# Transformer encoder layer with differential attention and a Strassen-style MLP

A Trainium2 kernel in Tile, and a series of changes to it. Each change is traced through the code, then its result is given.

The kernel runs one encoder layer over 1,280 tokens: input projections, two kinds of attention head, an output projection, a squared-ReLU MLP, a gated embedding step and a final norm. Large matmuls split each operand into a float32r high part and a low remainder and accumulate three products in PSUM on TensorE, while ScalarE and VectorE evacuate, and they and GpSimd split and normalise. The MLP's first product is built from seven block products, listed in `O1`, over column halves of 384 and 256. Named single-buffer slots (`H`, `L`, `W`, `Q`, `T`) are handed from one phase to the next, and a loop over `side` interleaves the output projection with the norms, transposes and first weight splits. Semaphores and slot waits are derived from the tile accesses; the conditions on `steps`, `normed` and `op_done` fix the order in which the code claims each slot.

## The inputs

The reference program's inputs, by name, type and shape:

~~~text
x_prompt: float32 [1, 1024, 1024]
x_sample: float32 [1, 256, 1024]
p_prompt: float32 [1, 1, 1024, 256]
p_sample: float32 [1, 1, 256, 256]
w_in: float32 [1, 1024, 2304]
g_mix: float32 [1, 1024]
lambda_q1: float32 [1, 64]
lambda_k1: float32 [1, 64]
lambda_q2: float32 [1, 64]
lambda_k2: float32 [1, 64]
g_subln: float32 [1, 128]
g_qnorm: float32 [1, 64]
g_knorm: float32 [1, 64]
w_out: float32 [1, 1024, 1024]
g_mlp: float32 [1, 1024]
w_ff1: float32 [1, 1024, 4096]
w_ff2: float32 [1, 4096, 1024]
g_ple: float32 [1, 1024]
w_ple_gate: float32 [1, 1024, 1024]
w_ple_proj: float32 [1, 256, 1024]
g_final: float32 [1024]
~~~

## The kernel

This version passes the check below. Parts that the changes do not touch are left out, as marked.

~~~python
import collections
import contextlib
import functools
import itertools
from contextlib import ExitStack
import numpy as np
import concourse.bass as bass
import concourse.tile as tile
from concourse import mybir
from concourse.masks import make_identity
from concourse._compat import with_exitstack
F32 = mybir.dt.float32
F32R = mybir.dt.float32r
F16 = mybir.dt.float16
AF = mybir.ActivationFunctionType
ALU = mybir.AluOpType
AX = mybir.AxisListType
PSUM = bass.MemoryType.PSUM
DRAM = bass.MemoryType.DRAM
P = 128
D = 1024
KD = D // P
NP_TOK = 1024
NS_TOK = 256
T = NP_TOK + NS_TOK
NT = T // P
DFF = 4096
PLE = 256
SEGS = ((0, NP_TOK), (NP_TOK, NS_TOK))
TCH = ((0, 512), (512, 512), (1024, 256))
DISTW = 1920
DIST0 = 896
LAM_INIT = 0.2
SLOPES = [2.0 ** (-2.0 * (h + 1)) for h in range(4)]
def f(ap):
    return ap.bitcast(F32)
@with_exitstack
def encoder_kernel(ctx: ExitStack, tc: tile.TileContext, x, xT, pT, w_in, w_out, w_ff1, w_ff2, w_gate, w_proj,
                   g_mix, g_mlp, g_ple, g_subln, g_final, g_qn, g_kn, lams, rope, dist, y):
    nc = tc.nc
    pp2 = []
    LEAD = {4: 2000., 5: 2000., 6: 2000.}
    PRE = 14000
    Y = (2,0,0)
    QM = 0
    AW = (-7, -6, -5, -4)
    BW = (-6, -4)
    AVD = 2
    PHB = 4
    PLB = 4
    PB = 6
    QTB = 3
    WPB = 3
    OWV = ()
    TLAG = 1
    W1B = 7
    HNX = (1, 4)
    TRP = 4
    FIRST = ((1, 6), (6, 6), (7, 6), (5, 8))
    NBX = (1,)
    HCP = 3
    W1S = 3
    NBB = 6
    NTB = 2
    QB = 6
    W2B = 3
    W2R = 3
    ARB = 6
    AOB = 3
    LDA = 2
    LC = 500.0
    RATIO = 0.43
    V, S, G, PE = nc.vector, nc.scalar, nc.gpsimd, nc.tensor
    dma = nc.sync.dma_start
    chain = []
    def load(*args):
        with tc.issue_after(chain[-1].ins) if chain else contextlib.nullcontext():
            chain[:] = [dma(*args)]
        return chain[0]
    def pool(name, bufs=1, side=None, space=None, stack=None):
        kw = dict(name=name, bufs=bufs, reuse_waits="tile")
        if side:
            kw["side"] = side
        if space:
            kw["space"] = space
        return (stack or ctx).enter_context(tc.tile_pool(**kw))
    cp = pool("const", side="left")
    dp = ctx.enter_context(tc.tile_pool(name="dram", bufs=1, space=DRAM))
    qd = [dp.tile([2, P, T], F32, name=f"qd{i}") for i in range(8)]
    kd = [dp.tile([2, P, T], F32, name=f"kd{i}") for i in range(5)]
    vad = [dp.tile([T, 2, P], F32, name=f"vad{i}") for i in range(4)]
    vbd = [dp.tile([T, P], F32, name=f"vbd{i}") for i in range(2)]
    md = [dp.tile([P, 4, 2, T], F32, name=f"md{i}") for i in range(2)]
    MD = {ch: md[ch // 2 % 2][:, ch % 2 + ch // 4 * 2] for ch in range(8)}
    nc.scalar.preload_act_table_set("natural_log_exp_and_others")
    ident = cp.tile([P, P], F32, name="ident")
    make_identity(nc, ident)
    mean_m = cp.tile([P, P], F32, name="mean_m")
    V.memset(mean_m, 1.0 / P)
    eps_t = cp.tile([P, 1], F32, name="eps_t")
    V.memset(eps_t, 1e-5)
    def col(name, src, n):
        t = cp.tile([P, n], F32, name=name)
        load(t, src)
        return t
    gmix = cp.tile([P, KD], F32, name="gmix")
    neglam = cp.tile([P, 1], F32, name="neglam")
    def rsqrt(dst, src, scale, eps, tp, n, tag):
        vv = tp.tile([P, n], F32, tag=f"{tag}v", name=f"{tag}v")
        uu = tp.tile([P, n], F32, tag=f"{tag}u", name=f"{tag}u")
        V.tensor_scalar(vv, src, scale, eps, op0=ALU.mult, op1=ALU.add)
        S.activation(uu, vv, AF.Ln)
        S.activation(dst, uu, AF.Exp, scale=-0.5)
        if n == 1:
            S.activation(uu, dst, AF.Copy, scale=-0.5)
            V.scalar_tensor_tensor(vv, dst, dst, vv, op0=ALU.mult, op1=ALU.mult)
            V.scalar_tensor_tensor(dst, vv, -3.0, uu, op0=ALU.add, op1=ALU.mult)
            return
        V.tensor_tensor(uu, dst, dst, op=ALU.mult)
        V.tensor_tensor(uu, uu, vv, op=ALU.mult)
        V.tensor_scalar(uu, uu, -0.5, 1.5, op0=ALU.mult, op1=ALU.add)
        V.tensor_tensor(dst, dst, uu, op=ALU.mult)
    rstd1 = cp.tile([P, NT], F32, name="rstd1")
    def split3(ps, pairs, start=True, stop=True):
        n = len(pairs)
        for i, (a, b) in enumerate(pairs):
            PE.matmul(ps, a, b, start=start and i == 0, stop=stop and i == n - 1)
    w_dma = []
    WHB = 10
    RAWB = 6
    def load_w(src, cols, n, rawp, wp, tag, lo_eng, between={}, dma=dma):
# ... lines 132 to 135 left out
        for kk in range(KD // kn):
            if kk in between:
                between[kk]()
            raw = rawp.tile([P, kn, n], F32, tag="raw", name=f"raw{tag}", bufs=RAWB if n == 256 else 2)
            w_dma[:] = [dma(raw, src[kk * kn * P:(kk + 1) * kn * P, c0:c0 + n].rearrange("(k p) c -> p k c", p=P))]
            a = wp.tile([P, kn, n], F32R, tag="wh", name=f"wh{tag}", **kw)
            b = wp.tile([P, kn, n], F32R, tag="wl", name=f"wl{tag}", **kw)
# ... lines 143 to 152 left out
    xh = xp.tile([P, KD, T], F32R, name="xh")
    xl = xp.tile([P, KD, T], F32R, name="xl")
    R = xp.tile([P, T], F32, name="R")
# ... lines 156 to 159 left out
    def pj(name):
        return ppj.tile([P, 512], F32, tag="pj", name=name)
    def weave(main, side, ratio, stop=False):
# ... lines 163 to 175 left out
        if side is not None:
            drain(side)
    def drain(gen):
        for _ in gen:
            pass
    def mm_gen(ps, pairs, step=6):
        n = len(pairs)
        for i, (a, b) in enumerate(pairs):
            PE.matmul(ps, a, b, start=i == 0, stop=i == n - 1)
            if i % step == step - 1:
                yield step * ps.free_size() * 0.422
        if n % step:
            yield (n % step) * ps.free_size() * 0.422
    def load_x(t0, n, ks=KD, k1=0, kn=4, dma=dma, tag="xr"):
        for k0 in range(k1, k1 + ks, kn):
            xr = bp.tile([P, kn, n], F32, tag=tag, name="xr", bufs=2)
# ... lines 192 to 198 left out
    def stats_x(t0, n, dma=dma):
        for t in range(t0 // P, (t0 + n) // P):
            xt = bp.tile([P, D], F32, tag="xt", name="xt", bufs=2)
            dma(xt, x[t * P:(t + 1) * P, :])
            S.activation(xt, xt, AF.Square, accum_out=ss1[:, t:t + 1])
        t0, t1 = t0 // P, (t0 + n) // P
        rsqrt(rstd1[:, t0:t1], ss1[:, t0:t1], 1.0 / D, 1e-6, bp, t1 - t0, "r1")
    def tok_pairs(w, t):
        wh, wl = w
        c = slice(t * P, (t + 1) * P)
        pr = []
        for k in range(KD):
            pr += [(xh[:, k, c], wh[k]), (xh[:, k, c], wl[k]), (xl[:, k, c], wh[k])]
        return pr
    ss1 = bp.tile([P, NT], F32, name="ss1", bufs=1)
    cs = bp.tile([P, 2, NT, 64], F32, name="cs", bufs=1)
    rc, rs = cs[:, 0], cs[:, 1]
    gq = bp.tile([P, 64], F32, name="gq", bufs=1)
    gk = bp.tile([P, 64], F32, name="gk", bufs=1)
    def norm_rope(ps, t, nh, g):
        r1 = rstd1[:, t:t + 1]
        sq = bp.tile([P, 4, 64], F32, tag="sq", name="sq")
        zg = bp.tile([P, 4, 64], F32, tag="zg", name="zg")
# ... lines 222 to 225 left out
        ss = bp.tile([P, 4], F32, tag="ss", name="ss")
        V.tensor_reduce(out=ss[:, :nh], in_=sq[:, :nh], axis=AX.X, op=ALU.add)
        rr = bp.tile([P, 4], F32, tag="rr", name="rr")
        rsqrt(rr[:, :nh], ss[:, :nh], 1.0 / 64, 1e-6, bp, nh, f"rq{nh}")
        a = bp.tile([P, 4, 64], F32, tag="ra", name="ra")
        b = bp.tile([P, 4, 64], F32, tag="rb", name="rb")
# ... lines 232 to 239 left out
        o = bp.tile([P, 4, 64], F32, tag="ro", name="ro", bufs=3)
        V.tensor_tensor(o[:, :nh], a[:, :nh], rr[:, :nh, None].to_broadcast([P, nh, 64]), op=ALU.mult)
        return o.rearrange("p h d -> p (h d)")
    def b_unit(u, w, hook=None):
# ... lines 244 to 247 left out
        def finish(c0, cn, trp):
            for m in range(npair):
                hl = (bp.tile([P, 2, 512], F32R, tag="qkl", name="qkl", bufs=1) if kv
                      else bp.tile([P, 2, 512], F32R, tag="xr", name="qkl", bufs=2))
                S.activation(hl[:, 0, :cn], trp[m][:, :cn], AF.Copy)
                V.tensor_tensor(hl[:, 1, :cn], trp[m][:, :cn], f(hl[:, 0, :cn]), op=ALU.subtract)
                dst = kd[4] if kv else qd[4 + 2 * u + m]
                dma(dst[:, :, c0:c0 + cn].rearrange("v p t -> p v t"), f(hl[:, :, :cn]))
        def tr(args):
            o, t, c0, cn, trp = args
            for m in range(npair):
                PE.transpose(trp[m][:, t * P - c0:t * P - c0 + P], o[:, m * P:(m + 1) * P], ident)
            if (t + 1) * P == c0 + cn:
                finish(c0, cn, trp)
        for (c0, cn) in TCH:
            trp = None
            for t in range(c0 // P, (c0 + cn) // P):
# ... lines 265 to 267 left out
                ps = pss.pop(t, None) or pp1.tile([P, 512], F32, tag=tag, name="psb", bufs=2)
                if kv and t == 0:
                    pss[1] = pp1.tile([P, 512], F32, tag="pb", name="psb", bufs=2)
# ... lines 271 to 276 left out
                if kv:
                    hl = bp.tile([P, 2, 2, 64], F32R, tag="vbl", name="vbl")
# ... lines 279 to 285 left out
                if trp is None:
                    trp = [pp1.tile([P, 512], F32, tag=f"tr{m}", name="trb", bufs=2) for m in range(npair)]
# ... lines 288 to 292 left out
    def va_unit(u, w):
        for t in range(NT):
            ps = pj("psv")
            yield from mm_gen(ps[:, :256], tok_pairs(w, t))
            hl = bp.tile([P, 2, 2, P], F32R, tag="vl", name="vl")
# ... lines 298 to 303 left out
    def qk_unit(dst, scale, w):
        wh, wl = w
        for (c0, cn) in TCH:
# ... lines 307 to 311 left out
            hl = zp.tile([P, 2, 512], F32R, tag="zl", name="zl")
# ... lines 313 to 317 left out
    def qk_a(h):
        for c, dst, sc in ((512 + P * h, kd[h], 1.0), (P * h, qd[h], -0.125 / SLOPES[h])):
            w = load_w(w_in, c, P, rawp, wp, "a", G, dma=load)
            yield from qk_unit(dst, sc, w)
    def wload(c, between={}, dma=dma):
        return load_w(w_in, c, 256, bp, bp, "p", V, between, dma)
# ... lines 324 to 326 left out
    stats_x(0, 256, load)
    load_x(256, 256, dma=load)
    load(gk, g_kn.to_broadcast([P, 64]))
    load(cs.rearrange("p a t d -> p (a t d)"), rope)
    stats_x(256, 256, load)
    load(gq, g_qn.to_broadcast([P, 64]))
    S.activation(gq, gq, AF.Copy, scale=0.125)
    def hook(t):
        if t in (0, 2, 4):
            load_x(512 + P * t, 256, dma=load)
            stats_x(512 + P * t, 256, load)
    gens = [b_unit(2, w_kv, hook), va_unit(0, w_va0)]
    for n in range(NT // 2):
        for g in gens:
            for _ in itertools.islice(g, 4 if n == 0 and g is gens[0] else 8):
                pass
    for g in gens:
        drain(g)
    gple = col("gple", g_ple, KD)
    gsub = col("gsub", g_subln, 1)
    S.activation(gsub, gsub, AF.Copy, scale=1.0 - LAM_INIT)
    lam_t = bp.tile([P, D], F32, tag="xt", name="lam_t", bufs=2)[:, :256].rearrange("p (a b) -> p a b", a=4)
    load(lam_t.rearrange("p a b -> p (a b)"), lams.to_broadcast([P, 256]))
    lam_p = bp.tile([P, 2, 64], F32, name="lam_p", bufs=1)
    V.tensor_tensor(lam_p, lam_t[:, 0::2, :], lam_t[:, 1::2, :], op=ALU.mult)
    lam_e = bp.tile([P, 2], F32, name="lam_e", bufs=1)
    V.tensor_reduce(out=lam_e, in_=lam_p, axis=AX.X, op=ALU.add)
    S.activation(lam_e, lam_e, AF.Exp)
    V.tensor_tensor(neglam, lam_e[:, 1:2], lam_e[:, 0:1], op=ALU.subtract)
    V.tensor_scalar(neglam, neglam, -LAM_INIT, None, op0=ALU.add)
    ones = bp.tile([P, P], F32, name="ones", bufs=1)
    V.memset(ones, 1.0)
    for (c0, cn) in TCH:
        ps = pj("psr")
        for t in range(c0 // P, (c0 + cn) // P):
            dg = bp.tile([P, P], F32, tag="dg", name="dg")
            V.tensor_scalar(dg, ident, rstd1[:, t:t + 1], None, op0=ALU.mult)
            PE.matmul(ps[:, t * P - c0:t * P - c0 + P], ones, dg, start=True, stop=True)
        S.activation(R[:, c0:c0 + cn], ps[:, :cn], AF.Copy)
    weave(b_unit(0, wload(1536, dma=load)), va_unit(1, wload(1280, dma=load)), 1.0)
    weave(b_unit(1, wload(1792, dma=load)), qk_a(0), 1.0)
    bs.close()
    ats = ExitStack()
    ap = pool("ap", side="left", bufs=1, stack=ats)
    pp = pool("pp", space=PSUM, bufs=1, stack=ats)
    TILES = {
        "mm": ([P, 2], F32, 4), "ll": ([P, 2], F32, 4), "rl": ([P, 2], F32, 4),
        "o": ([P, 256], F32, 3), "osq": ([P, 256], F32, 1), "or": ([P, 256], F32, 1), "pad": ([P, 16], F32, 1),
        "kt": ([P, T], F32R, 3), f"vt{P}": ([P, NT, P], F32R, 1), "ph": ([P, 2, 256], F32R, PHB), "pl": ([P, 2, 256], F32R, PLB),
        "qt": ([P, 2, 2, 256], F32R, QTB), "p": ([P, 1024], F32, PB), "dist": ([P, DISTW], F16, 1),
        f"vt{2 * P}": ([P, NT, 2 * P], F32R, 1), "pq": ([P, 256], F32, 4), "ml": ([P, 2, 256], F32R, 1),
    }
    MT = 0
    def tl(tag):
        shape, dt, bufs = TILES[tag]
        return ap.tile(shape, dt, tag=tag, name=tag, bufs=bufs)
# ... lines 383 to 385 left out
    def flush():
        todo, deferred[:] = deferred[:], []
        for fn in todo:
            fn()
    def load_k(i, c):
        kt = tl("kt")
        for v in range(2):
            dma(f(kt[v * 64:(v + 1) * 64, :]), kd[i][v, c * 64:(c + 1) * 64, :])
        return kt
    def load_v(src):
        n = src.shape[1]
        vt = tl(f"vt{n}")
        dma(f(vt[:]), src.rearrange("(j p) e -> p j e", p=P))
        return vt
    def load_q(i, t0):
        qt = tl("qt")
        for dup in range(2):
            if QM:
                dma(f(qt[dup * 64:(dup + 1) * 64]), qd[i][:, :, t0:t0 + 256].rearrange("v (c d) t -> d c v t", d=64))
                continue
            for c in range(2):
                dma(f(qt[dup * 64:(dup + 1) * 64, c]),
                    qd[i][:, c * 64:(c + 1) * 64, t0:t0 + 256].rearrange("v d t -> d v t"))
        return qt
    dst_t = tl("dist")
    md_done = {}
    kv = {}
    vals = {}
    rounds = collections.defaultdict(list)
    PH = {n: i for i, n in enumerate(("ld", "tr", "mx", "hi", "ex", "cb", "st", "lo", "qk", "fill", "av", "fin"))}
    def at(r, ph, fn):
        rounds[r].append((PH[ph], len(rounds[r]), fn))
    def mixed_out(r, ch, t0, get):
        st = {}
        def hi():
            st["hl"] = tl("ml")
            S.activation(st["hl"][:, 0], get(), AF.Copy)
        def lo():
            hl = st["hl"]
            G.tensor_tensor(hl[:, 1], get(), f(hl[:, 0]), op=ALU.subtract)
            dma(MD[ch][:, :, t0:t0 + 256], f(hl[:]))
            md_done[ch, t0] = True
        at(r, "fin", hi)
        at(r + 1, "fin", lo)
    def plan_unit(kind, idx, t0, c, b, shared):
# ... lines 431 to 441 left out
        def start():
# ... lines 443 to 451 left out
            if c == 0:
                shared["q"] = load_q(idx, t0)
        def values():
            n = ("A", idx) if is_a else ("B", (idx - 4) // 2)
            if n not in vals:
                vals[n] = load_v(vad[idx].rearrange("t v d -> t (v d)") if is_a else vbd[n[1]])
            st["v"] = vals[n]
        at(when[0] - 3, "ld", start)
        at(when[0], "st", values)
        def qk(i, cc):
            ps = pp.tile([P, 1024], F32, tag="sc", name="sc", bufs=2)
            kt = st["k"][cc] if is_a else st["k"]
            for v in range(2):
                for h0 in range(0, sn, 512):
                    n = min(512, sn)
                    PE.matmul(ps[:, h0:h0 + n], shared["q"][:, cc, v, i * P:(i + 1) * P],
                              kt[:, s0 + h0:s0 + h0 + n], start=v == 0, stop=v == 1)
            st["ps", i, cc] = ps
            return sn * 0.844
        def mx(i, cc):
            ps = st["ps", i, cc]
            p = tl("p" if full else "pq")
            st["p"][i, cc] = p
            if is_a:
                if cc == 0:
                    st["m", i], st["l", i], st["r", i] = (tl(n) for n in ("mm", "ll", "rl"))
                off = DIST0 - (t0 - s0 + i * P)
                V.tensor_tensor_reduce(out=p[:, :sn], in0=ps[:, :sn], in1=dst_t[:, off:off + sn], scale=SLOPES[idx],
                                       scalar=3.0e38, op0=ALU.add, op1=ALU.min, accum_out=st["m", i][:, cc:cc + 1])
            else:
                st["m", i], st["l", i], st["r", i] = (tl(n) for n in ("mm", "ll", "rl"))
                V.tensor_reduce(out=st["m", i][:, 0:1], in_=ps[:, :sn], axis=AX.X, op=ALU.max, negate=True)
        def ex(i, cc):
            p = st["p"][i, cc]
            if is_a:
                S.activation(p[:, :sn], p[:, :sn], AF.Exp, scale=-1.0, bias=st["m", i][:, cc:cc + 1],
                             accum_out=st["l", i][:, cc:cc + 1])
            else:
                S.activation(p[:, :sn], st["ps", i, cc][:, :sn], AF.Exp, scale=1.0, bias=st["m", i][:, 0:1],
                             accum_out=st["l", i][:, 0:1])
# ... lines 492 to 510 left out
        def tr(j2):
            t = pp.tile([P, 2, 256], F32, tag="tr", name="tr", bufs=2)
            for jj in range(2):
                j = 2 * j2 + jj
                for i in range(2):
                    PE.transpose(t[:, jj, i * P:(i + 1) * P], st["ws"][i][:, j * P:(j + 1) * P], ident)
            st["tr", j2] = t
            return 436.0
        def hi(j2):
            ph = tl("ph")
            S.activation(ph, st["tr", j2], AF.Copy)
            st["ph", j2] = ph
        def lo(j2):
            pl = tl("pl")
            V.tensor_tensor(pl, st["tr", j2], f(st["ph", j2][:]), op=ALU.subtract)
            st["pl", j2] = pl
# ... lines 527 to 544 left out
        if is_a:
            def f1():
                o = st["o"] = tl("o")
                sq = st["sq"] = tl("osq")
                S.activation(sq, st["av"][:, :256], AF.Square)
                S.activation(o, st["av"][:, :256], AF.Copy, scale=gsub)
            def f2():
                st["ms"] = pp.tile([P, 2, 256], F32, tag="tr", name="ms", bufs=2)[:, 0] if MT else st["av"][:, 256:]
                PE.matmul(st["ms"], mean_m, st["sq"], start=True, stop=True)
                return 430.0
            def f3():
                r, vv = tl("or"), st["sq"]
                st["or"] = r
                S.activation(r, st["ms"], AF.Ln, bias=eps_t)
                S.activation(r, r, AF.Exp, scale=-0.5)
                V.scalar_tensor_tensor(vv, st["ms"], 1e-5, r, op0=ALU.add, op1=ALU.mult)
            def f4():
                r, vv, o = st["or"], st["sq"], st["o"]
                G.tensor_tensor(vv, vv, r, op=ALU.mult)
                G.tensor_scalar(vv, vv, -0.5, 1.5, op0=ALU.mult, op1=ALU.add)
                G.tensor_tensor(r, r, vv, op=ALU.mult)
                G.tensor_tensor(o, o, r, op=ALU.mult)
# ... lines 567 to 572 left out
            def f1():
                if c == 0:
                    shared["mx"] = tl("o")
                x_, y_ = slice(c * 64, c * 64 + 64), slice(64 - c * 64, P - c * 64)
                tm = tl("osq")
                S.activation(tm[x_], st["av"][y_, :256], AF.Copy)
                V.tensor_tensor(shared["mx"][x_], st["av"][x_, :256], tm[x_], op=ALU.add)
# ... lines 580 to 595 left out
    def qk_dma(n):
        raws = []
        for kk in range(2):
            raw = rawp.tile([P, 4, P], F32, tag="raw", name="rawq", bufs=2)
            c0 = qk_items[n][1]
            dma(raw, w_in[kk * 512:(kk + 1) * 512, c0:c0 + P].rearrange("(k p) c -> p k c", p=P))
            raws.append(raw)
        return raws
    def qk_split(raws):
        wh, wl = [], []
        for raw in raws:
            a = wp.tile([P, 4, P], F32R, tag="wh", name="whq")
            b = wp.tile([P, 4, P], F32R, tag="wl", name="wlq")
            S.activation(a, raw, AF.Copy)
            G.tensor_tensor(b, raw, f(a[:]), op=ALU.subtract)
            wh += [a[:, i] for i in range(4)]
            wl += [b[:, i] for i in range(4)]
        return wh, wl
    qk_done = []
    def qk_rest():
        w = qk_split(qk_dma(0))
        for n, (h, col, dst, sc) in enumerate(qk_items):
# ... lines 618 to 620 left out
            for ci, (c0, cn) in enumerate(TCH):
# ... lines 622 to 626 left out
                def evac(ps=ps, c0=c0, cn=cn, dst=dst, sc=sc, eng=V if LV and not more and ci == 2 else G):
                    hl = zp.tile([P, 2, 512], F32R, tag="zl", name="zl")
                    z = f(hl[:, 1, :cn])
                    V.scalar_tensor_tensor(z, ps[:, :cn], sc, R[:, c0:c0 + cn], op0=ALU.mult, op1=ALU.mult)
                    S.activation(hl[:, 0, :cn], z, AF.Copy)
                    eng.tensor_tensor(hl[:, 1, :cn], z, f(hl[:, 0, :cn]), op=ALU.subtract)
                    dma(dst[:, :, c0:c0 + cn].rearrange("v p t -> p v t"), f(hl[:, :, :cn]))
# ... lines 634 to 640 left out
    def slot(tag, shape, dt, name):
        return slot_pool[tag].tile(shape, dt, tag=tag, name=name, bufs=1)
    def open_slots(pool_, tags):
        for tag in tags:
            slot_pool[tag] = pool_
            size = {"H": 2560, "L": 2560, "W": 1024, "Q": 1280, "T": 512}[tag[0]]
            slot(tag, [P, size], F32, tag)
    def open_out_proj():
        xs.close()
        fr = pool("fr", side="right")
        open_slots(fr, [f"H{i}" for i in range(7)] + [f"W{i}" for i in range(9)])
        op_state["h"] = [slot(f"H{j}", [P, 2560], F32, "h_sb") for j in range(NT // 2)]
    TORD = (0, 1, 2, 3, 8, 9, 4, 5, 6, 7)
    def h_row(t):
        j, half = divmod(TORD.index(t), 2)
        return op_state["h"][j][:, half * D:half * D + D]
    RO = 1
    LV = 0
    raw_n = itertools.count()
    ow_n = itertools.count()
    mt_n = itertools.count()
    def opw_dma(ch):
        n = next(raw_n) % 2
        raws = [op_state["h"][2 * n + i + RO][:, 2 * D:] for i in range(2)]
        for i in range(2):
            dma(raws[i], w_out[ch * P:(ch + 1) * P, i * 512:i * 512 + 512])
        return raws
    def opw_split(raws):
        n = next(ow_n) % 5
        if n < 2:
            w = slot(f"H{5 + n}", [P, 2, D], F32R, "ow")
            a, b = w[:, 0], w[:, 1]
        else:
            a, b = (slot(f"W{2 * n - 4 + i}", [P, D], F32R, "ow")[:] for i in range(2))
        for i, raw in enumerate(raws):
            c = slice(i * 512, i * 512 + 512)
            S.activation(a[:, c], raw, AF.Copy)
            G.tensor_tensor(b[:, c], raw, f(a[:, c]), op=ALU.subtract)
        return a, b
    def out_proj(chs, ws, ahead, banks, first):
        raws = []
        for n, ch in enumerate(chs):
            if n >= len(ws):
                raws.append(opw_dma(ch))
                if len(raws) == 2:
                    for _ in range(Y[0]):
                        yield 0.0
                    ws.append(opw_split(raws.pop(0)))
        while raws:
            for _ in range(Y[1]):
                yield 0.0
            ws.append(opw_split(raws.pop(0)))
        nb = 0
        for it, t in enumerate(TORD):
            while any((ch, t // 2 * 256) not in md_done for ch in chs):
                yield 0.0
            mt = slot(f"W{6 + next(mt_n) % 2}", [P, 4, 2, P], F32R, "mt")
            d = dma(f(mt[:]), md[0 if first else 1][:, :, :, t * P:(t + 1) * P])
            if first:
                with tc.issue_after(d.ins):
                    for t_ in TORD[it + 2 if it else 0:it + 3]:
                        dma(h_row(t_), x[t_ * P:(t_ + 1) * P])
            if it == 0:
                for _ in range(Y[2]):
                    yield 0.0
            for n0 in range(0, D, 512):
                ps = banks[nb % len(banks)]("pso")
                nb += 1
                pr = []
                for i in range(4):
                    mh, ml = (mt[:, i, v, :] for v in range(2))
                    a, b = (w[:, n0:n0 + 512] for w in ws[i])
                    pr += [(mh, a), (mh, b), (ml, a)]
                yield from mm_gen(ps, pr, 3)
                def evac(ps=ps, t=t, n0=n0):
                    h = h_row(t)[:, n0:n0 + 512]
                    V.tensor_tensor(h, ps, h, op=ALU.add)
# ... lines 718 to 746 left out
    for r in range(min(rounds), last + 1):
# ... lines 748 to 761 left out
        for ph, _, fn in todo:
            if ph >= PH["fill"]:
                fn()
    flush()
    ats.close()
    HT = T // 2
    HP = NT // 2
    HC = HCP * P
    HS = (slice(0, HC), slice(HC, HT))
    pp2.append(pool("pp2", space=PSUM, bufs=1))
    bank = lambda tag, name: pj(name) if tag == "pj" else pp2[0].tile([P, 512], F32, tag=tag, name=name, bufs=2)
    banks2.append(lambda name: bank("f2", name))
    fl = pool("fl", side="left")
    open_slots(fl, [f"L{i}" for i in range(1, 8)] + ["W9", "T2"])
    HSLOT = {1: 0, 6: 1, 7: 2, 5: 3, 4: 5, 2: 6, 3: 4}
    LO = {i: slot(f"L{i}", [P, 4, HT], F32R, f"nlo{i}") for i in range(1, 8)}
    HI = {}
    nts = ExitStack()
    ntp = pool("ntp", side="left", stack=nts)
    gbc = [f(LO[i][:, :, HT - P:]) for i in (2, 3)]
    gd = dp.tile([1, D], F32, name="gd")
    dma(gd, g_mlp)
    for i in range(2):
        dma(gbc[i], gd[:, i * 512:i * 512 + 512].to_broadcast([P, 512]).rearrange("p (k t) -> p k t", t=P))
    hd = [dp.tile([P, HP, D], F32, name=f"hd{i}") for i in range(2)]
    NP1 = DFF // 256
    NB = NP1 // 2
    ad = {i: [dp.tile([2, P, HT], F32, name=f"ad{i}_{b}") for b in range(NB)] for i in range(1, 8)}
    hn = {}
    w1_n = itertools.count()
    def w1_load(p, kh):
        raw = slot(("W8", "W9", "W10")[next(w1_n) % 3], [P, 4, 256], F32, "w1r")
        dma(raw, w_ff1[kh * 512:kh * 512 + 512, p * 256:(p + 1) * 256].rearrange("(k p) c -> p k c", p=P))
        w1raw.setdefault(p, []).append(raw)
    def mlp_norm(t):
        j, half = divmod(TORD.index(t), 2)
        h = h_row(t)
        dma(hd[half][:, j], h)
        pos = 2 * j + half
        hn[t] = (slot("W3", [P, D], F32, "hn") if pos in HNX else
                 ntp.tile([P, D], F32, tag="hn", name="hn", bufs=2))
        ss = ntp.tile([P, 1], F32, tag="nss", name="nss", bufs=2)
        S.activation(hn[t], h, AF.Square, accum_out=ss)
        rs = ntp.tile([P, 1], F32, tag="nrs", name="nrs", bufs=2)
        rsqrt(rs, ss, 1.0 / D, 1e-6, ntp, 1, f"n{half}")
        for i in range(2):
            c = slice(i * 512, i * 512 + 512)
            V.scalar_tensor_tensor(hn[t][:, c].rearrange("p (k t) -> p k t", t=P),
                                   h[:, c].rearrange("p (k t) -> p k t", t=P), rs, gbc[i], op0=ALU.mult, op1=ALU.mult)
    quarter = {}
    def mlp_transpose(pos):
        j, half = divmod(pos, 2)
        src = hn.pop(TORD[pos])
        for kh in range(2):
            tr = pp2[0].tile([P, 4, P], F32, tag="f1" if pos % 2 and pos < TRP else "tr", name="trn", bufs=2)
            for k in range(4):
                PE.transpose(tr[:, k], src[:, (kh * 4 + k) * P:(kh * 4 + k + 1) * P], ident)
            if j in NBX and kh == 0:
                if half == 0:
                    quarter[j] = slot("W2", [P, 2, 4, P], F32, "nb")
                b = quarter[j][:, half]
            else:
                b = ntp.tile([P, 4, P], F32, tag="nb", name="nb", bufs=NBB)
            quarter[j, kh, half] = b
            S.activation(b, tr, AF.Copy)
            yield 436.0
        if half and j < HP - 1:
            for i, b in mlp_sums(j):
                if j >= DIRECT.get(i, HP):
                    n_split(i, slice(j * P, (j + 1) * P), V, b)
                else:
                    G.dma_start(f(LO[i][:, :, j * P:(j + 1) * P]), b)
    DIRECT = {1: 1, 6: 2, 7: 3, 4: 3, 5: 3}
    def mlp_sums(j):
        b11, b21, b12, b22 = (quarter.pop((j, kh, half)) for half in range(2) for kh in range(2))
        def sum_(x, y, op, n):
            if n < 2 or j == HP - 1:
                b = ntp.tile([P, 4, P], F32, tag="nt", name="nt", bufs=NTB)
            else:
                b = op_state["h"][n + 1][:, 2 * D:].rearrange("p (k t) -> p k t", t=P)
            V.tensor_tensor(b, x, y, op=op)
            return b
        yield 1, b11
        t3 = sum_(b22, b12, ALU.subtract, 0)
        t2 = sum_(t3, b11, ALU.add, 1)
        yield 6, t2
        yield 7, t3
        yield 4, sum_(b21, t2, ALU.subtract, 2)
        yield 5, sum_(b12, b11, ALU.subtract, 3)
        yield 2, b21
        yield 3, b22
    def transposes():
        for pos in range(NT):
            yield from mlp_transpose(pos)
    O1 = (1, 6, 7, 5, 4, 2, 3)
    WSLOT = dict(zip(O1, (3, 6, 7, 0, 1, 4, 5)))
    WN = {}
    def w1_ops(p):
        r0, r1 = w1raw.pop(p)
        a11, a12, a21, a22 = r0[:, :, 0:P], r1[:, :, 0:P], r0[:, :, P:], r1[:, :, P:]
        ws = WN[p] = {}
        GS = G if p else V
        def split(i, src, eng=V):
            hl = slot(f"W{WSLOT[i]}", [P, 2, 4, P], F32R, "w1")
            h, l = ws[i] = hl[:, 0], hl[:, 1]
            S.activation(h, src, AF.Copy)
            eng.tensor_tensor(l, src, f(h), op=ALU.subtract)
        split(1, a11)
        t = slot("W2", [P, 2, 4, P], F32, "w1s")
        s3, s2 = t[:, 0], t[:, 1]
        GS.tensor_tensor(s3, a11, a21, op=ALU.subtract)
        GS.tensor_tensor(s2, a22, s3, op=ALU.subtract)
        yield
        split(6, s2)
        yield
        s4 = slot("T2", [P, 4, P], F32, "w1s")
        GS.tensor_tensor(s4, a12, s2, op=ALU.subtract)
        split(7, s3)
        yield
        s1 = slot("W2", [P, 4, P], F32, "w1s")
        GS.tensor_tensor(s1, a21, a22, op=ALU.add)
        split(5, s1)
        yield
        split(4, a22, GS)
        yield
        split(2, a12, GS)
        yield
        split(3, s4)
        if 0 < p < NP1 - 1:
            w1_load(p + 1, 1)
            if p + 2 < NP1:
                w1_load(p + 2, 0)
        yield
    def n_split(i, c, lo_eng, src=None):
        if src is None:
            src = f(LO[i][:, :, c])
        if i not in HI:
            HI[i] = slot(f"H{HSLOT[i]}", [P, 4, HT], F32R, f"nhi{i}")
        S.activation(HI[i][:, :, c], src, AF.Copy)
        lo_eng.tensor_tensor(LO[i][:, :, c], src, f(HI[i][:, :, c]), op=ALU.subtract)
    trs, steps, normed = transposes(), 0, 0
    w1raw = {}
    def first(i):
        n_split(i, slice(0, min(HC, DIRECT.get(i, HP) * P)), V)
    ahead = [(4 * HCP + 1, 6, lambda: next(ops0))] + [(4 * HCP + 1, n, lambda i=i: first(i)) for i, n in FIRST]
    for n, c in enumerate(side):
        flush()
        if n == 0:
            w1_load(0, 0)
            w1_load(0, 1)
            ops0 = w1_ops(0)
        while normed < len(op_done):
            mlp_norm(op_done[normed])
            normed += 1
        if c and n % 2 and steps < 2 * (len(op_done) - TLAG):
            next(trs)
            steps += 1
        if ahead and ahead[0][0] <= steps and ahead[0][1] <= normed:
            ahead.pop(0)[2]()
    flush()
    while normed < len(op_done):
        mlp_norm(op_done[normed])
        normed += 1
    drain(trs)
    for _, _, fn in ahead:
        fn()
    slots = itertools.cycle(("f1", "pj", "f2", "tr"))
    q_n = itertools.count()
    class Unit1:
        qs = {}
        def __init__(self, p, halves):
            self.p, self.halves = p, halves
            self.q = self.qs.setdefault(p, {})
# ... lines 935 to 950 left out
            def q(n):
                if n not in self.q:
                    t = slot(f"Q{next(q_n) % 3}", [P, 2, HT], F32, "q")
                    for x, m in enumerate((1, 6) if n in (1, 6) else (7, 5)):
                        self.q[m] = t[:, x]
                return self.q[n][:, c]
            def out(n, fi, th):
                if fi == th:
                    V.scalar_tensor_tensor(q(n), q(n), 0.0, q(n), op0=ALU.max, op1=ALU.mult)
                else:
                    S.activation(q(n), q(n), AF.Relu)
                    S.activation(q(n), q(n), AF.Square)
                if h == 1 and n != 6:
                    keep(n, self.q[n])
            def keep(n, t):
                dma(ad[{1: 1, 7: 2, 5: 4}.get(n, n)][self.p // 2][self.p % 2], t)
# ... lines 967 to 987 left out
        def sums(self):
            def keep(i, t):
                dma(ad[i][self.p // 2][self.p % 2], t)
            a11, a21, a12, a22 = (self.q[n] for n in (1, 6, 7, 5))
            s = slot("Q3", [P, 2, HT], F32, "qs")
            s3, s2 = s[:, 0], s[:, 1]
            V.tensor_tensor(s3, a11, a21, op=ALU.subtract)
            keep(7, s3)
            V.tensor_tensor(s2, a22, s3, op=ALU.subtract)
            keep(6, s2)
            V.tensor_tensor(a21, a21, a22, op=ALU.add)
            keep(5, a21)
            V.tensor_tensor(s3, a12, s2, op=ALU.subtract)
            keep(3, s3)
    units = [Unit1(0, (0,)), Unit1(0, (1,))] + [Unit1(p, (0, 1)) for p in range(1, NP1)]
    drain(ops0)
    for i in O1[4:]:
        first(i)
    for i, b in mlp_sums(HP - 1):
        n_split(i, slice(HT - P, HT), V, b)
    nts.close()
    fqs = ExitStack()
# ... lines 1010 to 1013 left out
    w1_load(2, 0)
    n2 = [lambda i=i: n_split(i, slice(HC, HT - P), V) if DIRECT.get(i, HP) > 3 else None for i in O1]
    O2 = (1, 7, 6, 4, 5, 3, 2)
    NM = NB * len(O2)
    OPS = {}
    AR, WR, acc = {}, {}, {}
    AOS, WOS, ARS, WRS = ("H0", "H2", "H3"), ("H1", "L7", "L5"), ("L1", "L6"), ("W8", "W9", "Q0", "Q1", "Q2", "Q3")
    WSRC = {1: ((0, 0),), 7: ((1, 1), (0, 1)), 6: ((1, 0),), 4: (), 5: ((0, 1), (0, 0)), 3: ((1, 1),), 2: ((1, 0),)}
    KTS = ("W3", "W6", "W7", "W0", "W1", "W4", "W5", "W2")
# ... lines 1023 to 1058 left out
    hq = {}
    def h_of(j, half, n):
        return hq[half, n][:, j]
    def load_h(half, n, tag):
        t = hq[half, n] = slot(tag, [P, HP, 512], F32, "hq")
        dma(t, hd[half][:, :, n * 512:n * 512 + 512])
    BANKS = ("f2 pj f1 f2 tr", "pj tr f1 f2 pj", "f2 tr f1 pj tr", "f2 pj f1 f2 tr", "tr pj f1 f2 pj",
# ... lines 1066 to 1083 left out
        def add(e, d, x):
            e.tensor_tensor(d, d, x, op=ALU.add)
# ... lines 1086 to 1122 left out
    FORD = [TORD[2 * j + h] for h in (1, 0) for j in range(HP)]
    gw, pw, n3 = [], [], {}
    g_n = itertools.count()
    def w_raw(src):
        n = next(g_n)
        t = slot("W10" if n < 4 else f"W{8 + n % 2}", [P, D], F32, "graw")
        dma(t, src)
        return t
# ... lines 1131 to 1140 left out
    def proj_w(k, tag):
        raw = w_raw(w_proj[k * P:(k + 1) * P, :])
        t = slot(tag, [P, 2, D], F32R, "pw")
        S.activation(t[:, 0], raw, AF.Copy)
        V.tensor_tensor(t[:, 1], raw, f(t[:, 0]), op=ALU.subtract)
        pw.append((t[:, 0], t[:, 1]))
    gi_n = itertools.count()
    def h_half(t, n):
        j, half = divmod(TORD.index(t), 2)
        return h_of(j, half, n)
    def gate_input(t):
        n3_ = slot(("H5", "L4")[next(gi_n) % 2], [P, 2, KD, P], F32R, "n3")
        n3h, n3l = n3_[:, 0], n3_[:, 1]
        for n in range(2):
            tr = pp2[0].tile([P, 4, P], F32, tag="tr", name="trg", bufs=2)
# ... lines 1156 to 1159 left out
        ss = gq_.tile([P, 2], F32, tag="gss", name="gss")
        for n in range(2):
            jk = gq_.tile([P, 512], F32, tag="yt", name="gjk", bufs=4)
            S.activation(jk, h_half(t, n), AF.Square, accum_out=ss[:, n:n + 1])
        V.tensor_tensor(ss[:, 0:1], ss[:, 0:1], ss[:, 1:2], op=ALU.add)
        rn = gq_.tile([P, 1], F32, tag="grn", name="grn")
# ... lines 1166 to 1168 left out
    QUADS = {2: (0, 0, "H6"), 3: (0, 1, "L2"), 4: (1, 0, "H4"), 5: (1, 1, "L3")}
# ... lines 1170 to 1192 left out
    for ti, t in enumerate(FORD):
# ... lines 1194 to 1197 left out
        pr_ = gq_.tile([P, 2, P], F32, tag="pr", name="pr")
        dma(pr_, pT[:, t * P:(t + 1) * P].rearrange("(k p) t -> p k t", p=P))
        p_h = gq_.tile([P, 2, P], F32R, tag="p_h", name="p_h")
        p_l = gq_.tile([P, 2, P], F32R, tag="p_l", name="p_l")
# ... lines 1202 to 1204 left out
        ss = gq_.tile([P, 3], F32, tag="fss", name="fss")
# ... lines 1206 to 1209 left out
        def gate(i):
# ... lines 1211 to 1217 left out
            e = gq_.tile([P, 512], F32, tag="ge", name="ge", bufs=3)[:, :nn]
            d = gq_.tile([P, 512], F32, tag="gd", name="gd")[:, :nn]
# ... lines 1220 to 1235 left out
        def add(i, e, pq):
            n0, nn = pieces[i]
            n = slice(n0, n0 + nn)
            V.tensor_tensor(e, pq, e, op=ALU.mult)
            h = h_half(t, n0 // 512)[:, n0 % 512:n0 % 512 + nn]
            (V if last else G).tensor_tensor(h, h, e, op=ALU.subtract)
            S.activation(e, h, AF.Square, accum_out=ss[:, i:i + 1])
# ... lines 1243 to 1254 left out
        rf = gq_.tile([P, 1], F32, tag="rf", name="rf")
        rsqrt(rf, ss[:, 0:1], 1.0 / D, 1e-6, gq_, 1, "rf")
        for n0 in range(0, D, 512):
            n = slice(n0, n0 + 512)
            yt = gq_.tile([P, 512], F32, tag="yt", name="yt", bufs=4)
            V.scalar_tensor_tensor(yt, h_half(t, n0 // 512), rf, gfin[:, n], op0=ALU.mult, op1=ALU.mult)
            dma(y[t * P:(t + 1) * P, n], yt)
def _rope_tables():
    def angles(s):
        rows = s // 64
        r = np.repeat(np.arange(rows), 64).astype(np.float32)
        c = np.tile(np.arange(64), rows).astype(np.float32)
        fr = np.float32(10000.0) ** (-np.arange(0, 32, 2).astype(np.float32) / np.float32(32))
        fr = fr.astype(np.float32)
        return r[:, None] * fr, c[:, None] * fr
    cs, sn = [], []
    for s in (NP_TOK, NS_TOK):
        ar, ac = angles(s)
        cs.append(np.concatenate([np.cos(ar), np.cos(ar), np.cos(ac), np.cos(ac)], 1))
        sn.append(np.concatenate([-np.sin(ar), np.sin(ar), -np.sin(ac), np.sin(ac)], 1))
    return np.concatenate(cs).astype(np.float32), np.concatenate(sn).astype(np.float32)
def kernel(x_prompt, x_sample, p_prompt, p_sample, w_in, g_mix, lambda_q1, lambda_k1, lambda_q2, lambda_k2, g_subln,
           g_qnorm, g_knorm, w_out, g_mlp, w_ff1, w_ff2, g_ple, w_ple_gate, w_ple_proj, g_final):
    import concourse.bacc as _bacc
    from concourse.bass_utils import run_bass_kernel_spmd as _run
    c = np.ascontiguousarray
    x = np.concatenate([np.asarray(x_prompt)[0], np.asarray(x_sample)[0]])
    pe = np.concatenate([np.asarray(p_prompt)[0, 0], np.asarray(p_sample)[0, 0]])
    rope = c(np.stack(_rope_tables()).reshape(2, NT, P, 64).transpose(2, 0, 1, 3).reshape(P, -1))
    dist = np.abs(np.arange(P)[:, None] - (np.arange(DISTW)[None, :] - DIST0)).astype(np.float16)
    arrays = {
        "x": c(x), "xT": c(x.T), "pT": c(pe.T),
        "w_in": c(np.asarray(w_in)[0]), "w_out": c(np.asarray(w_out)[0]),
        "w_ff1": c(np.asarray(w_ff1)[0]), "w_ff2": c(np.asarray(w_ff2)[0]),
        "w_gate": c(np.asarray(w_ple_gate)[0]), "w_proj": c(np.asarray(w_ple_proj)[0]),
        "g_mix": c(np.asarray(g_mix)[0].reshape(KD, P).T), "g_mlp": c(np.asarray(g_mlp)[0].reshape(1, D)),
        "g_ple": c(np.asarray(g_ple)[0].reshape(KD, P).T), "g_subln": c(np.asarray(g_subln)[0].reshape(P, 1)),
        "g_final": c(np.asarray(g_final).reshape(1, D)),
        "g_qn": c(np.asarray(g_qnorm)[0].reshape(1, 64)), "g_kn": c(np.asarray(g_knorm)[0].reshape(1, 64)),
        "lams": c(np.concatenate([np.asarray(a)[0] for a in (lambda_q1, lambda_k1, lambda_q2, lambda_k2)])
                  .reshape(1, 256)),
        "rope": rope, "dist": dist,
    }
    nc = _bacc.Bacc("TRN2", target_bir_lowering=False, num_devices=1)
    args = [nc.dram_tensor(f"in_{n}", a.shape, mybir.dt.from_np(a.dtype), kind="ExternalInput").ap()
            for n, a in arrays.items()]
    yo = nc.dram_tensor("y", (T, D), F32, kind="ExternalOutput").ap()
    with tile.TileContext(nc, schedule_with_timeline_sim=True) as tc:
        encoder_kernel(tc, *args, yo)
    r = _run(nc, [{f"in_{n}": a for n, a in arrays.items()}], core_ids=[0])
    out = np.asarray(r.results[0]["y"])
    return out[None, :NP_TOK], out[None, NP_TOK:]
~~~

## The check

Each version is built for the chip and then run in the instruction-level simulator with its race detector on. The run must end, and the outputs must be finite and agree with the reference within bounds. A version can fail by a data race (a PSUM bank conflict among them), a semaphore race, a deadlock, NaN or inf, wrong values, a read of memory that it has not written, or a refusal by the build. The simulator fills memory that was never written with NaN and refuses most reads of bytes that still belong to an earlier tile. Tile gives a tile its slot at its first write; tiles of one tag take their slots in the order in which the code first writes them, while other ready work may be reordered; a deadlock over slots is found when the kernel is built.

## Change 1, to the kernel above

~~~diff
--- before.py
+++ after.py
@@ -41,7 +41,8 @@
     pp2 = []
     LEAD = {4: 2000., 5: 2000., 6: 2000.}
     PRE = 14000
-    Y = (2,0,0)
+    Y = (2,0,2)
+    NPR = 400
     QM = 0
     AW = (-7, -6, -5, -4)
     BW = (-6, -4)
@@ -54,7 +55,7 @@
     OWV = ()
     TLAG = 1
     W1B = 7
-    HNX = (1, 4)
+    HNX = {1: 'W3', 4: 'W3', 9: 'W5'}
     TRP = 4
     FIRST = ((1, 6), (6, 6), (7, 6), (5, 8))
     NBX = (1,)
@@ -104,6 +105,9 @@
         load(t, src)
         return t
     gmix = cp.tile([P, KD], F32, name="gmix")
+    gmlp = cp.tile([P, KD], F32, name="gmlp")
+    eps6 = cp.tile([P, 1], F32, name="eps6")
+    V.memset(eps6, 1e-6)
     neglam = cp.tile([P, 1], F32, name="neglam")
     def rsqrt(dst, src, scale, eps, tp, n, tag):
         vv = tp.tile([P, n], F32, tag=f"{tag}v", name=f"{tag}v")
@@ -343,6 +347,7 @@
     for g in gens:
         drain(g)
     gple = col("gple", g_ple, KD)
+    load(gmlp, g_mlp)
     gsub = col("gsub", g_subln, 1)
     S.activation(gsub, gsub, AF.Copy, scale=1.0 - LAM_INIT)
     lam_t = bp.tile([P, D], F32, tag="xt", name="lam_t", bufs=2)[:, :256].rearrange("p (a b) -> p a b", a=4)
@@ -658,7 +663,6 @@
     LV = 0
     raw_n = itertools.count()
     ow_n = itertools.count()
-    mt_n = itertools.count()
     def opw_dma(ch):
         n = next(raw_n) % 2
         raws = [op_state["h"][2 * n + i + RO][:, 2 * D:] for i in range(2)]
@@ -694,7 +698,7 @@
         for it, t in enumerate(TORD):
             while any((ch, t // 2 * 256) not in md_done for ch in chs):
                 yield 0.0
-            mt = slot(f"W{6 + next(mt_n) % 2}", [P, 4, 2, P], F32R, "mt")
+            mt = slot(("W6", "W7", "W8")[it % 3 if first or it < 6 else it % 2], [P, 4, 2, P], F32R, "mt")
             d = dma(f(mt[:]), md[0 if first else 1][:, :, :, t * P:(t + 1) * P])
             if first:
                 with tc.issue_after(d.ins):
@@ -778,11 +782,6 @@
     HI = {}
     nts = ExitStack()
     ntp = pool("ntp", side="left", stack=nts)
-    gbc = [f(LO[i][:, :, HT - P:]) for i in (2, 3)]
-    gd = dp.tile([1, D], F32, name="gd")
-    dma(gd, g_mlp)
-    for i in range(2):
-        dma(gbc[i], gd[:, i * 512:i * 512 + 512].to_broadcast([P, 512]).rearrange("p (k t) -> p k t", t=P))
     hd = [dp.tile([P, HP, D], F32, name=f"hd{i}") for i in range(2)]
     NP1 = DFF // 256
     NB = NP1 // 2
@@ -798,16 +797,18 @@
         h = h_row(t)
         dma(hd[half][:, j], h)
         pos = 2 * j + half
-        hn[t] = (slot("W3", [P, D], F32, "hn") if pos in HNX else
+        hn[t] = (slot(HNX[pos], [P, D], F32, "hn") if pos in HNX else
                  ntp.tile([P, D], F32, tag="hn", name="hn", bufs=2))
         ss = ntp.tile([P, 1], F32, tag="nss", name="nss", bufs=2)
-        S.activation(hn[t], h, AF.Square, accum_out=ss)
-        rs = ntp.tile([P, 1], F32, tag="nrs", name="nrs", bufs=2)
-        rsqrt(rs, ss, 1.0 / D, 1e-6, ntp, 1, f"n{half}")
-        for i in range(2):
-            c = slice(i * 512, i * 512 + 512)
-            V.scalar_tensor_tensor(hn[t][:, c].rearrange("p (k t) -> p k t", t=P),
-                                   h[:, c].rearrange("p (k t) -> p k t", t=P), rs, gbc[i], op0=ALU.mult, op1=ALU.mult)
+        u, v, rs = (ntp.tile([P, 1], F32, tag=f"n{n}{half}", name=f"n{n}", bufs=1) for n in "uvr")
+        with tc.high_priority(offset=NPR):
+            S.activation(hn[t], h, AF.Square, accum_out=ss)
+            S.activation(u, ss, AF.Ln, scale=1.0 / D, bias=eps6)
+            V.tensor_scalar(v, ss, 1.0 / D, 1e-6, op0=ALU.mult, op1=ALU.add)
+            S.activation(rs, u, AF.Exp, scale=-0.5)
+            V.scalar_tensor_tensor(v, rs, rs, v, op0=ALU.mult, op1=ALU.mult)
+            V.tensor_scalar(v, v, -0.5, 1.5, op0=ALU.mult, op1=ALU.add)
+            V.tensor_scalar(hn[t], h, rs, v, op0=ALU.mult, op1=ALU.mult)
     quarter = {}
     def mlp_transpose(pos):
         j, half = divmod(pos, 2)
@@ -858,6 +859,9 @@
     WN = {}
     def w1_ops(p):
         r0, r1 = w1raw.pop(p)
+        for k in range(KD):
+            r = (r0, r1)[k // 4][:, k % 4]
+            G.tensor_scalar(r, r, gmlp[:, k:k + 1], 1.0, op0=ALU.mult, op1=ALU.mult)
         a11, a12, a21, a22 = r0[:, :, 0:P], r1[:, :, 0:P], r0[:, :, P:], r1[:, :, P:]
         ws = WN[p] = {}
         GS = G if p else V
@@ -899,14 +903,14 @@
             HI[i] = slot(f"H{HSLOT[i]}", [P, 4, HT], F32R, f"nhi{i}")
         S.activation(HI[i][:, :, c], src, AF.Copy)
         lo_eng.tensor_tensor(LO[i][:, :, c], src, f(HI[i][:, :, c]), op=ALU.subtract)
-    trs, steps, normed = transposes(), 0, 0
+    trs, steps, normed, ops0 = transposes(), 0, 0, None
     w1raw = {}
     def first(i):
         n_split(i, slice(0, min(HC, DIRECT.get(i, HP) * P)), V)
     ahead = [(4 * HCP + 1, 6, lambda: next(ops0))] + [(4 * HCP + 1, n, lambda i=i: first(i)) for i, n in FIRST]
     for n, c in enumerate(side):
         flush()
-        if n == 0:
+        if len(op_done) >= 6 and ops0 is None:
             w1_load(0, 0)
             w1_load(0, 1)
             ops0 = w1_ops(0)
@@ -1287,7 +1291,7 @@
         "w_in": c(np.asarray(w_in)[0]), "w_out": c(np.asarray(w_out)[0]),
         "w_ff1": c(np.asarray(w_ff1)[0]), "w_ff2": c(np.asarray(w_ff2)[0]),
         "w_gate": c(np.asarray(w_ple_gate)[0]), "w_proj": c(np.asarray(w_ple_proj)[0]),
-        "g_mix": c(np.asarray(g_mix)[0].reshape(KD, P).T), "g_mlp": c(np.asarray(g_mlp)[0].reshape(1, D)),
+        "g_mix": c(np.asarray(g_mix)[0].reshape(KD, P).T), "g_mlp": c(np.asarray(g_mlp)[0].reshape(KD, P).T),
         "g_ple": c(np.asarray(g_ple)[0].reshape(KD, P).T), "g_subln": c(np.asarray(g_subln)[0].reshape(P, 1)),
         "g_final": c(np.asarray(g_final).reshape(1, D)),
         "g_qn": c(np.asarray(g_qnorm)[0].reshape(1, 64)), "g_kn": c(np.asarray(g_knorm)[0].reshape(1, 64)),
@@ -1299,7 +1303,7 @@
     args = [nc.dram_tensor(f"in_{n}", a.shape, mybir.dt.from_np(a.dtype), kind="ExternalInput").ap()
             for n, a in arrays.items()]
     yo = nc.dram_tensor("y", (T, D), F32, kind="ExternalOutput").ap()
-    with tile.TileContext(nc, schedule_with_timeline_sim=True) as tc:
+    with tile.TileContext(nc, schedule_with_timeline_sim=True, trace_sim=True) as tc:
         encoder_kernel(tc, *args, yo)
     r = _run(nc, [{f"in_{n}": a for n, a in arrays.items()}], core_ids=[0])
     out = np.asarray(r.results[0]["y"])
~~~

The change moves the `g_mlp` scaling from `mlp_norm` to the raw weights in `w1_ops`, rewrites the norm, and rotates `mt` over three slots. Two things are to be checked: whether each `gmlp` column scales its own 128 rows of `w_ff1` once before any split reads them, and whether the last `mt` tile in `W8` is written before `w1_load(0, 0)` takes that slot.

The host passes `reshape(KD, P).T`, so column `k` of `gmlp` holds the gains of rows `k * 128` to `k * 128 + 127`. `w1_load` puts rows 0 to 511 of `w_ff1` in `r0` and 512 to 1023 in `r1`, four blocks of 128 each. The loop pairs `(r0, r1)[k // 4][:, k % 4]` with `gmlp[:, k:k + 1]`, which are the same 128 rows for all eight `k`. It stands above `split(1, a11)` and follows `w1raw.pop(p)`, so each block is scaled once, in place, and every later read depends on that write. `mlp_norm` no longer applies the gain.

In the second `out_proj` pass, `W8` serves `it` 2 and 5, while `it` 6 to 9 take `W6`, `W7`, `W6`, `W7`. `w1_load(0, 0)` draws `W8` once `len(op_done) >= 6`, when position 5 has already been evacuated and its `mt` written. Position 9's `hn` claims `W5` before `split(3, s4)` does. So in `W8` and `W5` no earlier tile queues behind a later one.

Verdict: it passes the check.

Result: the version passed the check.

## Change 2, on top of change 1

~~~diff
--- before.py
+++ after.py
@@ -42,7 +42,6 @@
     LEAD = {4: 2000., 5: 2000., 6: 2000.}
     PRE = 14000
     Y = (2,0,2)
-    NPR = 400
     QM = 0
     AW = (-7, -6, -5, -4)
     BW = (-6, -4)
@@ -57,7 +56,7 @@
     W1B = 7
     HNX = {1: 'W3', 4: 'W3', 9: 'W5'}
     TRP = 4
-    FIRST = ((1, 6), (6, 6), (7, 6), (5, 8))
+    FIRST = ((1, 6), (6, 6), (7, 6))
     NBX = (1,)
     HCP = 3
     W1S = 3
@@ -792,6 +791,10 @@
         raw = slot(("W8", "W9", "W10")[next(w1_n) % 3], [P, 4, 256], F32, "w1r")
         dma(raw, w_ff1[kh * 512:kh * 512 + 512, p * 256:(p + 1) * 256].rearrange("(k p) c -> p k c", p=P))
         w1raw.setdefault(p, []).append(raw)
+    norm_ends = []
+    def behind_norm(fn):
+        with tc.issue_after(norm_ends[0].ins), tc.issue_after(norm_ends[1].ins):
+            return fn()
     def mlp_norm(t):
         j, half = divmod(TORD.index(t), 2)
         h = h_row(t)
@@ -801,14 +804,14 @@
                  ntp.tile([P, D], F32, tag="hn", name="hn", bufs=2))
         ss = ntp.tile([P, 1], F32, tag="nss", name="nss", bufs=2)
         u, v, rs = (ntp.tile([P, 1], F32, tag=f"n{n}{half}", name=f"n{n}", bufs=1) for n in "uvr")
-        with tc.high_priority(offset=NPR):
-            S.activation(hn[t], h, AF.Square, accum_out=ss)
-            S.activation(u, ss, AF.Ln, scale=1.0 / D, bias=eps6)
-            V.tensor_scalar(v, ss, 1.0 / D, 1e-6, op0=ALU.mult, op1=ALU.add)
-            S.activation(rs, u, AF.Exp, scale=-0.5)
-            V.scalar_tensor_tensor(v, rs, rs, v, op0=ALU.mult, op1=ALU.mult)
-            V.tensor_scalar(v, v, -0.5, 1.5, op0=ALU.mult, op1=ALU.add)
-            V.tensor_scalar(hn[t], h, rs, v, op0=ALU.mult, op1=ALU.mult)
+        S.activation(hn[t], h, AF.Square, accum_out=ss)
+        S.activation(u, ss, AF.Ln, scale=1.0 / D, bias=eps6)
+        V.tensor_scalar(v, ss, 1.0 / D, 1e-6, op0=ALU.mult, op1=ALU.add)
+        ends = [S.activation(rs, u, AF.Exp, scale=-0.5)]
+        V.scalar_tensor_tensor(v, rs, rs, v, op0=ALU.mult, op1=ALU.mult)
+        V.tensor_scalar(v, v, -0.5, 1.5, op0=ALU.mult, op1=ALU.add)
+        ends.append(V.tensor_scalar(hn[t], h, rs, v, op0=ALU.mult, op1=ALU.mult))
+        norm_ends[:] = ends
     quarter = {}
     def mlp_transpose(pos):
         j, half = divmod(pos, 2)
@@ -878,10 +881,10 @@
         yield
         split(6, s2)
         yield
+        split(7, s3)
+        yield
         s4 = slot("T2", [P, 4, P], F32, "w1s")
         GS.tensor_tensor(s4, a12, s2, op=ALU.subtract)
-        split(7, s3)
-        yield
         s1 = slot("W2", [P, 4, P], F32, "w1s")
         GS.tensor_tensor(s1, a21, a22, op=ALU.add)
         split(5, s1)
@@ -907,7 +910,7 @@
     w1raw = {}
     def first(i):
         n_split(i, slice(0, min(HC, DIRECT.get(i, HP) * P)), V)
-    ahead = [(4 * HCP + 1, 6, lambda: next(ops0))] + [(4 * HCP + 1, n, lambda i=i: first(i)) for i, n in FIRST]
+    ahead = [(4 * HCP + 1, 6, lambda: next(ops0))] + [(4 * HCP + 1, 6, lambda: next(ops0))] * 2 + [(4 * HCP + 1, n, lambda i=i: first(i)) for i, n in FIRST]
     for n, c in enumerate(side):
         flush()
         if len(op_done) >= 6 and ops0 is None:
@@ -1004,9 +1007,9 @@
             V.tensor_tensor(s3, a12, s2, op=ALU.subtract)
             keep(3, s3)
     units = [Unit1(0, (0,)), Unit1(0, (1,))] + [Unit1(p, (0, 1)) for p in range(1, NP1)]
-    drain(ops0)
-    for i in O1[4:]:
-        first(i)
+    behind_norm(lambda: drain(ops0))
+    for i in O1[3:]:
+        behind_norm(lambda: first(i))
     for i, b in mlp_sums(HP - 1):
         n_split(i, slice(HT - P, HT), V, b)
     nts.close()
~~~

The change takes two more `ops0` steps from the `ahead` list, reorders `w1_ops`, and issues the remaining splits through `behind_norm`. Two things are to be checked: whether `first(5)`, now reached through `O1[3:]`, covers its columns of `HI[5]` before `Unit1` reads them, and whether the last `mt` tiles in `W6` and `W7` are written before `split(6, s2)` and `split(7, s3)` claim those slots.

`O1[3:]` is 5, 4, 2, 3, and `behind_norm` calls its lambda at once, so `first(5)` splits columns 0 to 383. `j` 3 adds 384 to 511 and the last loop 512 to 639. All 640 columns are covered.

In the second pass `it` 8 puts `mt` in `W6` and `it` 9 in `W7`. Transpose step 13 needs `12 < 2 * (len(op_done) - 1)`, so eight finished positions, while `out_proj` stands in `it` 8. That trip yields ten times: in each of two `n0` passes, twelve matmuls in threes give four yields and `yield 0.0` one more. `ahead` pops one entry per iteration, so the third `next(ops0)` reaches `split(7, s3)` and claims `W7` before `it` 9 is traced.

The last `mt` now waits for that `w1` tile. `Unit1(0, (1,))` must still read it against `HI[7]`, whose last 128 columns come from `t3`, that is `b22` minus `b12`, both transposes of position 9. Position 9's row needs the matmuls on the waiting `mt`. `W7` has one buffer, so nothing moves.

Verdict: it deadlocks.

Result: the version deadlocked.

~~~text
DeadlockException: Deadlock detected!
Tile w1r_10322 (needed by I-10323, InstDMACopy from kernel.py::792) is waiting for a slot of tag 'W9' of pool 'fl' (bufs=1); all of that tag's slots are held by w1r_9918.
Tile w1r_10320 (needed by I-10321, InstDMACopy from kernel.py::792) is waiting for a slot of tag 'W8' of pool 'fr' (bufs=1); all of that tag's slots are held by w1r_9916.
Tile mt_10143 (needed by I-10144, InstDMACopy from kernel.py::701) is waiting for a slot of tag 'W7' of pool 'fr' (bufs=1); all of that tag's slots are held by w1_10118.
Tile nhi2_10281 (needed by I-10400, InstActivation from kernel.py::907) is waiting for a slot of tag 'H6' of pool 'fr' (bufs=1); all of that tag's slots are held by ow_9345.
[cut]
~~~

## Change 3, on top of change 1

~~~diff
--- before.py
+++ after.py
@@ -42,8 +42,6 @@
     LEAD = {4: 2000., 5: 2000., 6: 2000.}
     PRE = 14000
     Y = (2,0,2)
-    NPR = 400
-    QM = 0
     AW = (-7, -6, -5, -4)
     BW = (-6, -4)
     AVD = 2
@@ -55,7 +53,7 @@
     OWV = ()
     TLAG = 1
     W1B = 7
-    HNX = {1: 'W3', 4: 'W3', 9: 'W5'}
+    HNX = (1, 4)
     TRP = 4
     FIRST = ((1, 6), (6, 6), (7, 6), (5, 8))
     NBX = (1,)
@@ -108,6 +106,8 @@
     gmlp = cp.tile([P, KD], F32, name="gmlp")
     eps6 = cp.tile([P, 1], F32, name="eps6")
     V.memset(eps6, 1e-6)
+    c15 = cp.tile([P, 1], F32, name="c15")
+    V.memset(c15, 1.5)
     neglam = cp.tile([P, 1], F32, name="neglam")
     def rsqrt(dst, src, scale, eps, tp, n, tag):
         vv = tp.tile([P, n], F32, tag=f"{tag}v", name=f"{tag}v")
@@ -378,7 +378,7 @@
         "mm": ([P, 2], F32, 4), "ll": ([P, 2], F32, 4), "rl": ([P, 2], F32, 4),
         "o": ([P, 256], F32, 3), "osq": ([P, 256], F32, 1), "or": ([P, 256], F32, 1), "pad": ([P, 16], F32, 1),
         "kt": ([P, T], F32R, 3), f"vt{P}": ([P, NT, P], F32R, 1), "ph": ([P, 2, 256], F32R, PHB), "pl": ([P, 2, 256], F32R, PLB),
-        "qt": ([P, 2, 2, 256], F32R, QTB), "p": ([P, 1024], F32, PB), "dist": ([P, DISTW], F16, 1),
+        "qt": ([P, 4, 256], F32R, QTB), "p": ([P, 1024], F32, PB), "dist": ([P, DISTW], F16, 1),
         f"vt{2 * P}": ([P, NT, 2 * P], F32R, 1), "pq": ([P, 256], F32, 4), "ml": ([P, 2, 256], F32R, 1),
     }
     MT = 0
@@ -405,12 +405,8 @@
     def load_q(i, t0):
         qt = tl("qt")
         for dup in range(2):
-            if QM:
-                dma(f(qt[dup * 64:(dup + 1) * 64]), qd[i][:, :, t0:t0 + 256].rearrange("v (c d) t -> d c v t", d=64))
-                continue
-            for c in range(2):
-                dma(f(qt[dup * 64:(dup + 1) * 64, c]),
-                    qd[i][:, c * 64:(c + 1) * 64, t0:t0 + 256].rearrange("v d t -> d v t"))
+            dma(f(qt[dup * 64:(dup + 1) * 64]),
+                qd[i][:, :, t0:t0 + 256].rearrange("v (c d) t -> d (v c) t", d=64))
         return qt
     dst_t = tl("dist")
     md_done = {}
@@ -469,7 +465,7 @@
             for v in range(2):
                 for h0 in range(0, sn, 512):
                     n = min(512, sn)
-                    PE.matmul(ps[:, h0:h0 + n], shared["q"][:, cc, v, i * P:(i + 1) * P],
+                    PE.matmul(ps[:, h0:h0 + n], shared["q"][:, 2 * v + cc, i * P:(i + 1) * P],
                               kt[:, s0 + h0:s0 + h0 + n], start=v == 0, stop=v == 1)
             st["ps", i, cc] = ps
             return sn * 0.844
@@ -663,6 +659,7 @@
     LV = 0
     raw_n = itertools.count()
     ow_n = itertools.count()
+    mt_n = itertools.count()
     def opw_dma(ch):
         n = next(raw_n) % 2
         raws = [op_state["h"][2 * n + i + RO][:, 2 * D:] for i in range(2)]
@@ -797,18 +794,19 @@
         h = h_row(t)
         dma(hd[half][:, j], h)
         pos = 2 * j + half
-        hn[t] = (slot(HNX[pos], [P, D], F32, "hn") if pos in HNX else
+        hn[t] = (slot("W3", [P, D], F32, "hn") if pos in HNX else
                  ntp.tile([P, D], F32, tag="hn", name="hn", bufs=2))
         ss = ntp.tile([P, 1], F32, tag="nss", name="nss", bufs=2)
+        S.activation(hn[t], h, AF.Square, accum_out=ss)
         u, v, rs = (ntp.tile([P, 1], F32, tag=f"n{n}{half}", name=f"n{n}", bufs=1) for n in "uvr")
-        with tc.high_priority(offset=NPR):
-            S.activation(hn[t], h, AF.Square, accum_out=ss)
-            S.activation(u, ss, AF.Ln, scale=1.0 / D, bias=eps6)
-            V.tensor_scalar(v, ss, 1.0 / D, 1e-6, op0=ALU.mult, op1=ALU.add)
-            S.activation(rs, u, AF.Exp, scale=-0.5)
-            V.scalar_tensor_tensor(v, rs, rs, v, op0=ALU.mult, op1=ALU.mult)
-            V.tensor_scalar(v, v, -0.5, 1.5, op0=ALU.mult, op1=ALU.add)
-            V.tensor_scalar(hn[t], h, rs, v, op0=ALU.mult, op1=ALU.mult)
+        S.activation(u, ss, AF.Ln, scale=1.0 / D, bias=eps6)
+        S.activation(v, ss, AF.Identity, scale=1.0 / D, bias=eps6)
+        S.activation(rs, u, AF.Exp, scale=-0.5)
+        S.activation(u, rs, AF.Square)
+        S.activation(u, u, AF.Copy, scale=v)
+        S.activation(u, u, AF.Identity, scale=-0.5, bias=c15)
+        S.activation(rs, rs, AF.Copy, scale=u)
+        S.activation(hn[t], h, AF.Copy, scale=rs)
     quarter = {}
     def mlp_transpose(pos):
         j, half = divmod(pos, 2)
@@ -1303,7 +1301,7 @@
     args = [nc.dram_tensor(f"in_{n}", a.shape, mybir.dt.from_np(a.dtype), kind="ExternalInput").ap()
             for n, a in arrays.items()]
     yo = nc.dram_tensor("y", (T, D), F32, kind="ExternalOutput").ap()
-    with tile.TileContext(nc, schedule_with_timeline_sim=True, trace_sim=True) as tc:
+    with tile.TileContext(nc, schedule_with_timeline_sim=True) as tc:
         encoder_kernel(tc, *args, yo)
     r = _run(nc, [{f"in_{n}": a for n, a in arrays.items()}], core_ids=[0])
     out = np.asarray(r.results[0]["y"])
~~~

The change computes the whole of `mlp_norm` with `S.activation`, returns position 9's `hn` to the `ntp` pool, and loads `qt` with one DMA per `dup` in a merged layout. Two things are to be checked: whether index `2 * v + cc` selects the block that the `(v c)` rearrangement stores there, and whether the in-place chain on `u`, `v` and `rs` yields the same refined reciprocal root.

`qd[i]` has the shape `[2, P, T]`, and `"v (c d) t -> d (v c) t"` with `d=64` makes `c` the inner half of the merged index. Its steps are `64 * T` for `c` and `128 * T` for `v`, so four equal steps cover the blocks in the order `2 * v + c`. `qk` reads `shared["q"][:, 2 * v + cc, ...]`, the block of that `v` and `cc`. The two `dup` loads fill partitions 0 to 63 and 64 to 127, the whole of `qt`.

The Trainium skill, under "ScalarE: Activation LUTs", gives an ACTIVATE as `func(scale * in + bias)`, with per-partition operands allowed. So `v` is the mean square plus 1e-6 and `rs` its approximate inverse root. `u` becomes `rs` squared, then times `v`, then 1.5 minus half of that; `rs` times `u` is one Newton step. Each in-place read depends on the tracked write before it. Position 9's `hn` takes the buffer of position 7, whose transposes need nothing from position 9.

Verdict: it passes the check.

Result: the version passed the check.
